# A change to a kernel

A Trainium2 kernel in Tile. Each change is traced through the code before it is run; then its result is given, and at the end why.

## The inputs

From the reference program:

~~~python
D_MODEL = 1024
BATCH = 1
SEQ = 256
DEPTH = 2
CHUNK = 64
HEAD_DIM = 64
ROT_DIM = HEAD_DIM // 4
ROPE_THETA = 500000.0
N_HEADS_A = 6
N_HEADS_B = 5
N_HEADS_C = 5
WIDTH_A = N_HEADS_A * HEAD_DIM
WIDTH_B = N_HEADS_B * HEAD_DIM
WIDTH_C = N_HEADS_C * HEAD_DIM
MIX_WIDTH = WIDTH_A + WIDTH_B + WIDTH_C
IDX_HEADS = 8
IDX_DIM = 64
TOPK_MAX = 256
PREV_CHUNKS = 8
BAND = (PREV_CHUNKS + 1) * CHUNK
REL_CLIP = 128
Q_BLOCK = 128
N_BRANCH = 3
FFN_HIDDEN = -(-8 * D_MODEL // (3 * 256)) * 256
RMS_EPS = 1e-6
FORGET_BIAS_LO = 2.0
FORGET_BIAS_HI = 6.0
SPLIT_SIZES = (WIDTH_A, WIDTH_A, WIDTH_A, IDX_HEADS * IDX_DIM, IDX_DIM, IDX_HEADS,
               3 * WIDTH_B, 3 * WIDTH_C, N_HEADS_C, N_BRANCH * D_MODEL)
IN_WIDTH = sum(SPLIT_SIZES)
N_MIXERS = 2
MOBA_HEADS = 16
MOBA_BLOCK = 256
MOBA_TOPK = 3
MOBA_Q_CHUNK = 32
DIL_GROUPS = ((128, 1), (512, 4), (2048, 16))
DIL_HEADS_PER_GROUP = 4
DIL_HEADS = DIL_HEADS_PER_GROUP * len(DIL_GROUPS)
DIL_BLOCK = 128
def setup_inputs(seed=0):
    out = dict(first_inputs(seed))
    for name, value in second_inputs(seed + 1).items():
        if name != "x":
            out[name + "_2"] = value
    return out
def setup_inputs(seed=0):
    import zlib
    import numpy as np
    out = dict(_drawn_inputs(seed))
    spreads = {}
    factors = {'ada_b': 3.32, 'norm1_g': 3.155}
    for name, (base, spread) in spreads.items():
        noise = np.random.default_rng([zlib.crc32(name.encode()), seed]).standard_normal(out[name].shape)
        drawn = base * np.exp(spread * noise) if base else spread * noise
        out[name] = __import__('jax').numpy.asarray(drawn.astype(out[name].dtype))
    for name, factor in factors.items():
        out[name] = (out[name] * factor).astype(out[name].dtype)
    return out
~~~

## The kernel

This version passes the check below. Parts that the changes do not touch are left out, as marked.

~~~python
import math
from contextlib import ExitStack
import numpy as np
import concourse.bacc as _bacc
import concourse.bass as bass
import concourse.bass_isa as bass_isa
import concourse.tile as _tile
from concourse import mybir
from concourse._compat import with_exitstack
from concourse.bass_utils import run_bass_kernel_spmd as _run
F32 = mybir.dt.float32
F32R = mybir.dt.float32r
# ... lines 13 to 15 left out
P = 128
D = 1024
KD = D // P
# ... lines 19 to 34 left out
O_KI = O_QI + 512
O_WI = O_KI + 64
O_B = O_WI + 8
O_C = O_B + 3 * WB
O_F = O_C + 3 * WC
O_G = O_F + HC
IN_WIDTH = O_G + 3 * D
def _cols(*spans):
    return np.concatenate([np.arange(a, b) for a, b in spans])
W_IN_BLOCKS = [
    _cols((O_QI, O_QI + 512)),
    _cols((O_KI, O_KI + 64), (O_KA, O_KA + WA), (O_WI, O_WI + 8), (O_F, O_F + HC)),
    _cols((O_QA, O_QA + WA)),
    _cols((O_VA, O_VA + WA)),
    _cols((O_B, O_B + WB), (O_B + WB, O_B + WB + 128)),
    _cols((O_B + WB + 128, O_B + 3 * WB)),
    _cols((O_C, O_C + WC), (O_C + WC, O_C + WC + 128)),
    _cols((O_C + WC + 128, O_C + 3 * WC)),
] + [_cols((O_G + 512 * i, O_G + 512 * (i + 1))) for i in range(6)]
START = (0, 1, 4)
W_IN_N = [len(b) + len(b) % 2 for b in W_IN_BLOCKS]
W_IN_OFF = np.concatenate([[0], np.cumsum(W_IN_N)]).tolist()
C_N1, C_N2, C_FG = 0, 16, 32
C_LMG, C_LMB, C_LPG, C_LPB = 40, 56, 72, 88
C_AB = 104
C_C = 120
C_INV = 128
N_COLS = 136
R_FG, R_LMG, R_LMB, R_LPG, R_LPB = 0, 1, 3, 5, 7
@with_exitstack
def tile_blocks(ctx, tc, x, pos, cols, rows, ada_b, ada_s, ada_w, w_s, w_in, b_in, rel, w_br, w_out,
                w_fi, w_fo, w_mq, w_mo, w_dq, w_do, w_pi, w_po, masks, ident, triu, rope2, out):
    nc = tc.nc
    PSUM = bass.MemoryType.PSUM
    ctx.enter_context(tc.manual_schedule())
    const = ctx.enter_context(tc.tile_pool(name="const", bufs=1))
    wpool = ctx.enter_context(tc.tile_pool(name="wpool", bufs=1))
    act = ctx.enter_context(tc.tile_pool(name="act", bufs=1))
    small = ctx.enter_context(tc.tile_pool(name="small", bufs=4))
    ps = ctx.enter_context(tc.tile_pool(name="ps", bufs=1, space=PSUM))
    uid = [0]
    def nm(s):
        uid[0] += 1
        return f"{s}_{uid[0]}"
    def acc_bank(name):
        return ps.tile([P, 512], F32, name=nm(name), tag="acc", bufs=4)
    def in_bank(name):
        return ps.tile([P, 512], F32, name=nm(name), tag="in", bufs=2)
    def tp_bank(name):
        return ps.tile([P, 512], F32, name=nm(name), tag="tp", bufs=2)
    def raw_tile(shape):
        return wpool.tile(shape, F32, name=nm("raw"), tag="raw", bufs=3)
    def whl_tile(shape, dt=F32R):
        return wpool.tile(shape, dt, name=nm("whl"), tag="whl", bufs=4)
    def b4(name):
        return act.tile([P, D], F32, name=nm(name), tag="b4", bufs=4)
    def kq(name, shape=None, dt=F32):
        return act.tile(shape or [P, 256], dt, name=nm(name), tag="kq", bufs=26)
    def pbuf(name):
        return act.tile([P, 512], F32, name=nm(name), tag="pb", bufs=4)
    def lgbuf(name):
        return act.tile([P, 384], F32, name=nm(name), tag="lg", bufs=8)
    def ga(name, shape=None, dt=F32):
        return act.tile(shape or [P, 512], dt, name=nm(name), tag="ga", bufs=8)
    def sm(name, w, bufs=4):
        return small.tile([P, w], F32, name=nm(name), tag=name, bufs=bufs)
    def flat(ap, off, kt, n):
        return ap[off:off + P * kt * n].rearrange("(p k n) -> p k n", p=P, k=kt)
    def mm3(bank, ah, al, wh, wl, start, stop):
        nc.tensor.matmul(bank, ah, wh, start=start, stop=False)
        nc.tensor.matmul(bank, ah, wl, start=False, stop=False)
        nc.tensor.matmul(bank, al, wh, start=False, stop=stop)
    def high(hi, src):
        nc.scalar.activation(hi, src, AF.Copy)
    def low(hi, lo, src):
        nc.vector.tensor_tensor(lo, src, hi.bitcast(F32), op=ALU.subtract)
    side = []
    due = []
    def later(n, f):
        due.append([n, f])
    def slot():
        ready = []
        for d in due:
            d[0] -= 1
            if d[0] <= 0:
                ready.append(d)
        for d in ready:
            due.remove(d)
            d[1]()
        for g in list(side):
            try:
                next(g)
            except StopIteration:
                side.remove(g)
        pump()
    def slots_until(done):
        while not done():
            slot()
    def split_later(hi, lo, src, then):
        high(hi, src)
        def f():
            low(hi, lo, src)
            then()
        later(1, f)
    groups = []
    weights = []
    num = dict(cursor=0, issued=0, taken=0, live=0, limit=4)
    def weight_parts(src, kt, n):
        w = {}
        weights.append(w)
        half = (kt + 1) // 2
        ks = (slice(0, half), slice(half, kt))
        def hi(i):
            if i == 0:
                num["live"] += 1
                w["raw"] = raw_tile([P, kt, n])
                nc.sync.dma_start(w["raw"], src)
                w["hl"] = whl_tile([P, 2, kt, n])
            high(w["hl"][:, 0, ks[i]], w["raw"][:, ks[i]])
        def lo(i):
            low(w["hl"][:, 0, ks[i]], w["hl"][:, 1, ks[i]], w["raw"][:, ks[i]])
            num["issued"] += i
        return hi, lo
    def weight_groups(specs):
        late = []
        for s in specs:
            if callable(s):
                groups.append((False, late + [s]))
                late = []
                continue
            hi, lo = weight_parts(*s)
            groups.append((True, [lambda hi=hi: hi(0)] + late))
            groups.append((False, [lambda hi=hi: hi(1), lambda lo=lo: lo(0)]))
            late = [lambda lo=lo: lo(1)]
        groups.append((False, late))
    def emit_group():
        if num["cursor"] >= len(groups):
            return False
        opens, fs = groups[num["cursor"]]
        if opens and num["live"] >= num["limit"]:
            if len(fs) < 2:
                return False
            fs.pop()()
            return True
        num["cursor"] += 1
        for f in fs:
            f()
        return True
    def pump():
        for _ in range(2):
            ahead = num["issued"] - num["taken"]
            if ahead >= AHEAD or not emit_group():
                return
            if ahead >= AHEAD - 1:
                return
    def take():
        while num["issued"] <= num["taken"]:
            assert emit_group()
        w = weights[num["taken"]]
        num["taken"] += 1
        return w["hl"][:, 0], w["hl"][:, 1]
    def release():
        num["live"] -= 1
    def wl(ap, off, kt, n):
        return flat(ap, off, kt, n), kt, n
    ada_res, ada_acc, acols = {}, {}, {}
    def ada_parts(l, s, g):
        st = {}
        def part(j):
            if j == 0:
                st["raw"] = raw_tile([P, 2, D])
                nc.sync.dma_start(st["raw"], flat(ada_w, ((l * 6 + s) * 4 + g) * P * 2 * D, 2, D))
                if g == 0:
                    ada_acc[(l, s)] = b4("adaacc")
            acc, src, k = ada_acc[(l, s)], st["raw"][:, j, :], 2 * g + j
            if k == 0:
                nc.vector.tensor_scalar(acc, src, cond[:, k:k + 1], None, op0=ALU.mult)
            else:
                nc.vector.scalar_tensor_tensor(acc, src, cond[:, k:k + 1], acc,
                                               op0=ALU.mult, op1=ALU.add)
            if k == KD - 1:
                later(1, lambda: ada_finish(l, s, acc))
        return [lambda: part(0), lambda: part(1)]
    def ada_finish(l, s, acc):
        nc.gpsimd.dma_start(acc[0:1, :], ada_b[l * 6 + s:l * 6 + s + 1, :], accum_op=ALU.add)
        nc.gpsimd.partition_all_reduce(acc, acc, channels=P, reduce_op=bass_isa.ReduceOp.add)
        if s in (2, 5):
            ada_res[(l, s)] = acc
            return
        v = acc.rearrange("p (k c) -> p k c", k=KD)
        nc.gpsimd.tensor_tensor(v, v, ident_sb.unsqueeze(1).broadcast_to([P, KD, P]), op=ALU.mult)
        def extract():
            col = sm("adacol", KD)
            nc.vector.tensor_reduce(col, v, mybir.AxisListType.X, ALU.add)
            ada_res[(l, s)] = col
        later(6, extract)
    def ada(l, s):
        slots_until(lambda: (l, s) in ada_res)
        return ada_res[(l, s)]
    def scale_col(l, s, gofs):
        if (l, s) not in acols:
            a = sm("acol", KD)
            nc.vector.tensor_scalar(a, ada(l, s), 1.0, None, op0=ALU.add)
# ... lines 238 to 249 stand in the diff
        return r
    def win_items(l, b):
        off = (l * W_IN_OFF[-1] + W_IN_OFF[b]) * D
        n = W_IN_N[b]
        return [wl(w_in, off + g * P * 4 * n, 4, n) for g in range(2)]
    def mixer_items(l):
        r = []
        for b in ([] if l == 0 else [0, 1, 4]) + [5, 2, 3, 6, 7]:
            r += win_items(l, b)
        for cb in range(2):
            for br in range(3):
                r += win_items(l, 8 + br * 2 + cb)
            for br in range(3):
                r.append(wl(w_br, ((l * 2 + cb) * 3 + br) * P * 3 * 512, 3, 512))
        return r + [wl(w_out, l * D * D + g * P * 4 * 512, 4, 512) for g in range(4)]
    def hidden_items(w1, w2, steps, per, base):
        total = steps * per
        r, done = [], 0
        for s in range(steps):
            r += [wl(w1, (base * steps + s) * D * 512 + g * P * 4 * 512, 4, 512) for g in range(2)]
            stop = total if s == steps - 1 else min(per * s, total - 3)
            if s >= 1 and stop > done:
                r += [wl(w2, (base * total + i) * P * 2 * D, 2, D) for i in range(done, stop)]
                done = stop
        return r
    def qkv_items(wq, npair, wo, kt):
        r = []
        for p in range(npair):
            r += [wl(wq, p * D * 384 + g * P * 4 * 384, 4, 384) for g in range(2)]
        return r + [wl(wo, g * P * kt * 512, kt, 512) for g in range(4)]
    hT = {}
    def new_hT(to):
        hi, lo = [act.tile([P, 2, KD, P], F32R, name=nm(z), tag=z, bufs=1) for z in ("hTh", "hTl")]
        for t in range(2):
            to[t] = hi[:, t], lo[:, t]
        return hi, lo
    def rstd_of(var, eps):
        r, r2 = sm("rstd", 1), sm("rstd2", 1)
        nc.vector.tensor_scalar(r, var, eps, None, op0=ALU.add)
        nc.gpsimd.tensor_tensor(r2, r, neghalf, op=ALU.pow)
        return r2
    def to_hT(t, g, y, a_col, s_col):
        if g == 0 and t == 0:
            new_hT(hT)
        hi, lo = hT[t]
        bank = tp_bank("tph")
        for j in range(4):
            k = 4 * g + j
            nc.tensor.transpose(bank[:, j * P:(j + 1) * P], y[:, k * P:(k + 1) * P], ident_sb)
        h = pbuf("hmod").rearrange("p (j c) -> p j c", j=4)
        for j in range(4):
            k = 4 * g + j
            src, a = bank[:, j * P:(j + 1) * P], a_col[:, k:k + 1]
            s = s_col[:, k:k + 1] if s_col is not None else None
# ... lines 304 to 312 left out
        high(hi[:, 4 * g:4 * g + 4, :], h)
        low(hi[:, 4 * g:4 * g + 4, :], lo[:, 4 * g:4 * g + 4, :], h)
    def load_row(r):
        row = b4("row")
        nc.scalar.dma_start(row, rows[r:r + 1, :].broadcast_to([P, D]))
        return row
    class RmsTail:
# ... lines 320 to 322 left out
        def partial(self, t, cb, bank):
            sl = slice(cb * 512, (cb + 1) * 512)
# ... lines 325 to 327 left out
            if t not in self.ss:
                self.ss[t] = sm("ss", 2)
                self.y[t] = b4("xn")
            nc.scalar.activation(self.y[t][:, sl], xt[t][:, sl], AF.Square, scale=1.0 / 32,
                                 accum_out=self.ss[t][:, cb:cb + 1])
        def finish(self, t):
# ... lines 334 to 337 left out
            for cb in range(2):
                sl = slice(cb * 512, (cb + 1) * 512)
# ... lines 340 to 347 left out
    class NormTail:
# ... lines 349 to 352 left out
        def partial(self, t, cb, bank):
            sl = slice(cb * 512, (cb + 1) * 512)
            if self.rows is None and self.final:
                self.rows = load_row(self.grow), load_row(self.brow)
            if t not in self.st:
                self.st[t] = small.tile([P, 2, 6], F32, name=nm("st"), tag="st", bufs=2)
# ... lines 359 to 361 left out
        def finish(self, t):
# ... lines 363 to 365 left out
            if self.final:
                g, b = self.rows
                for cb in range(2):
                    sl = slice(cb * 512, (cb + 1) * 512)
                    nc.vector.scalar_tensor_tensor(xt[t][:, sl], xt[t][:, sl], ag[:, 0:1], g[:, sl],
                                                   op0=ALU.subtract, op1=ALU.mult)
                for cb in range(2):
                    sl = slice(cb * 512, (cb + 1) * 512)
# ... lines 374 to 377 left out
            self.y[t] = b4("ln")
            for cb in range(2):
                sl = slice(cb * 512, (cb + 1) * 512)
                nc.vector.tensor_scalar(self.y[t][:, sl], xt[t][:, sl], ag[:, 0:1], r,
                                        op0=ALU.subtract, op1=ALU.mult)
# ... lines 383 to 401 left out
        at = {n - 3: [0], n - 2: [1]} if n > 4 else {n - 2: [0], n - 1: [1]}
# ... lines 403 to 412 left out
    def half(bank, t, gran, g, n):
        hh, hl = hT[t]
        wh, wlo = gran
        for j in range(4):
            k = 4 * g + j
            mm3(bank[:, 0:n], hh[:, k, :], hl[:, k, :], wh[:, j, :], wlo[:, j, :],
                k == 0, k == KD - 1)
# ... lines 420 to 447 left out
    def rope1_tables():
# ... lines 449 to 455 left out
        ang, kk, ab = [small.tile([P, 2, 8], F32, name=nm(z), tag=z, bufs=1)
# ... lines 457 to 460 left out
        nc.vector.tensor_scalar(kk, kk, magic, None, op0=ALU.subtract)
# ... lines 462 to 483 left out
    def rope16(view, t, nh):
        ab = kq("rab").rearrange("p (i h d) -> p i h d", i=2, d=16)
# ... lines 486 to 500 left out
    class Pair:
# ... lines 502 to 507 left out
        def done(self):
            self.count += 1
            if self.count == self.size:
                r = self.size * HD
                hi, lo = kq("oh", dt=F32R), kq("ol", dt=F32R)
                split_later(hi[0:r, :], lo[0:r, :], self.bank[0:r, 0:256],
                            lambda: self.sink((hi, lo, r)))
    def scores(q, k, extra=None):
        sc = in_bank("sc")
        for cs, qs, n in ((slice(0, P), slice(0, P), P), (slice(P, 384), slice(P, 256), 256)):
# ... lines 518 to 521 left out
    HALVES = ((0, slice(0, P)), (1, slice(P, 384)))
# ... lines 523 to 535 left out
    class Head:
# ... lines 537 to 539 left out
        def S(self):
# ... lines 541 to 547 left out
            else:
                nc.vector.tensor_tensor(nb, mx, fq, op=ALU.add)
                nc.vector.tensor_tensor(nb, fq, nb, op=ALU.subtract)
            self.sum = sm("sum", 2, 10)
            exp_head(self.lg, nb, self.sum)
        def N(self):
            r = sm("rc", 2, 8)
            nc.vector.reciprocal(r, self.sum)
# ... lines 556 to 570 left out
        live = []
# ... lines 572 to 592 left out
    def mixer(l, first):
        st, pbs, brows, unsig = {}, {}, {}, []
        fx = small.tile([P, 2, HC], F32, name=nm("fx"), tag="fx", bufs=2)
        wi = small.tile([P, 2, 8], F32, name=nm("wi"), tag="wi", bufs=2)
# ... lines 597 to 601 left out
        def v_and_bias():
            num["limit"] = 3
            both = whl_tile([P, 2 * D + HB * 384], F32)
            tb = both[:, 2 * D:].rearrange("p (h c) -> p h c", h=HB)
            nc.sync.dma_start(tb, rel[l])
            nc.gpsimd.tensor_tensor(tb, tb, masks_sb[:, 0:1, :].broadcast_to([P, HB, 384]),
                                    op=ALU.add)
            st["v"] = both[:, 0:2 * D].rearrange("p (t c) -> p t c", t=2)
            st["tb"] = tb
        def brow(b):
            n = W_IN_N[b]
            if b not in brows:
                brows[b] = act.tile([P, 512], F32, name=nm("brow"), tag="brow", bufs=2)
# ... lines 615 to 619 left out
        def post(b):
            def f(t, bank):
# ... lines 622 to 648 left out
                else:
# ... lines 650 to 652 left out
                    if "attended" in st:
                        later(2, sigmoids)
# ... lines 655 to 662 left out
        def tposes(order):
            for b in order:
                yield from wait(("post", b))
                yield
                if b == 0:
                    st["qi"] = dst = [kq("qi") for _ in range(4)]
                    jobs = [(col(b, P * p, P), P, dst[p], 1.0) for p in range(4)]
                elif b == 1:
                    dst = [kq("ki")] + [kq("ka") for _ in range(3)]
                    jobs = [(col(b, P * p, P), P, dst[p], 1.0) for p in range(4)]
                elif b == 2:
                    dst = [kq("qa") for _ in range(3)]
                    jobs = [(col(b, P * p, P), P, dst[p], 0.125) for p in range(3)]
                elif b in (4, 6):
                    qs, ks = [kq("qb") for _ in range(3)], [kq("kb") for _ in range(3)]
# ... lines 678 to 690 left out
        def index():
# ... lines 692 to 694 left out
            nc.gpsimd.tensor_copy(sidx, masks_sb[:, 0, :])
            for h in range(8):
                e = slice(h % 2 * HD, (h % 2 + 1) * HD)
# ... lines 698 to 704 left out
                later(1, add)
# ... lines 706 to 712 left out
                    nc.vector.match_replace(sidx[:, c], m8[t], sidx[:, c], TAKEN)
                yield
            nc.vector.tensor_scalar(sidx, sidx, -2.0e38, NEG, op0=ALU.is_gt, op1=ALU.mult)
            nc.vector.tensor_tensor(sidx, sidx, masks_sb[:, 0, :], op=ALU.add)
            st["sidx"] = sidx
        def forget():
            yield from wait("ct")
            lf, lm, fcs = [small.tile([P, 2, HC], F32, name=nm(z), tag=z, bufs=1)
                           for z in ("lf", "lm", "fcs")]
            nc.scalar.activation(lf, fx, AF.Abs)
            nc.scalar.activation(lf, lf, AF.Exp, scale=-1.0)
            nc.scalar.activation(lf, lf, AF.Ln, bias=1.0)
            nc.vector.tensor_scalar(lm, fx, 0.0, None, op0=ALU.min)
            yield
            nc.vector.tensor_tensor(lf, lm, lf, op=ALU.subtract)
            yield
            fps = tp_bank("fps")
            nc.tensor.matmul(fps[:, 0:HC], triu_sb, lf[:, 0, :], start=True, stop=True)
            nc.tensor.matmul(fps[:, HC:2 * HC], triu_sb, lf[:, 1, :], start=True, stop=False)
            nc.tensor.matmul(fps[:, HC:2 * HC], ones_sb, lf[:, 0, :], start=False, stop=True)
            nc.vector.tensor_copy(fcs, fps[:, 0:2 * HC])
            yield
            ftp = tp_bank("ftp")
            for t in range(2):
                nc.tensor.transpose(ftp[0:HC, t * P:(t + 1) * P], fcs[:, t, :], ident_sb)
            ft = kq("ft")[0:HC, :]
            nc.vector.tensor_scalar(ft, ftp[0:HC, 0:256], -1.0, None, op0=ALU.mult)
            yield
            st["f"] = (fcs, ft)
            st["c"] = st["ct"]
        ots = {0: [], 1: [], 2: []}
        heads = []
        def add_heads(br, nh, ready, qk, mask, voff, extra=None):
            pair = None
            for h in range(nh):
                if h % 2 == 0:
                    pair = Pair(min(2, nh - h), ots[br].append)
                e = slice(h % 2 * HD, (h % 2 + 1) * HD)
                vc = slice(voff + h * HD, voff + (h + 1) * HD)
                heads.append(Head(ready, lambda h=h, e=e: [z[h // 2][e, :] for z in qk()],
                                  lambda h=h: mask(h),
                                  lambda vc=vc: [st["v"][:, t, vc] for t in range(2)], pair, h % 2,
                                  (lambda h=h: extra(h)) if extra else None))
        add_heads(1, HB, lambda: "b" in st, lambda: st["b"], lambda h: st["tb"][:, h, :], VB)
        add_heads(0, HA, lambda: all(z in st for z in ("sidx", "qa", ("post", 3))),
                  lambda: (st["qa"], st["ka"]), lambda h: st["sidx"], VA)
        add_heads(2, HC, lambda: "c" in st, lambda: st["c"], lambda h: masks_sb[:, 1, :], VC,
                  lambda h: ((ident_sb[0:HC, h:h + 1].broadcast_to([HC, P]), st["f"][1]),
                             st["f"][0][:, :, h]))
        def attended():
            st["attended"] = True
        side.extend([tposes([0, 1, 4, 5, 2, 6, 7]), index(), forget(), pipeline(heads, attended)])
        def run(b):
            brow(b)
# ... lines 767 to 772 stand in the diff
        for b in (5, 2, 3, 6, 7):
            run(b)
        yt, yT = {}, {}
        def y_transposes(cb):
            for t in range(2):
                if not yT:
                    new_hT(yT)
                bank = tp_bank("tpy")
                for j in range(4):
                    k = 4 * cb + j
                    nc.tensor.transpose(bank[:, j * P:(j + 1) * P], yt[t][:, k * P:(k + 1) * P],
                                        ident_sb)
                hi, lo = [z[:, 4 * cb:4 * cb + 4, :] for z in yT[t]]
                src = bank.rearrange("p (k c) -> p k c", k=4)
                if cb == 0:
                    split_later(hi, lo, src, lambda: None)
                else:
                    high(hi, src)
                    low(hi, lo, src)
        for cb in range(2):
            sl = slice(cb * 512, (cb + 1) * 512)
            for br in range(3):
                run(8 + br * 2 + cb)
            if cb == 0:
                slots_until(lambda: "attended" in st and all(len(ots[z]) == 3 for z in range(3)))
                num["limit"] = 4
            sigmoids()
            for br in range(3):
                wh, wlo = take()
                for t in range(2):
                    bank = in_bank("br")
                    ts = slice(t * P, (t + 1) * P)
                    for k in range(3):
                        oh, ol, r = ots[br][k]
                        mm3(bank, oh[0:r, ts], ol[0:r, ts], wh[0:r, k, :], wlo[0:r, k, :],
                            k == 0, k == 2)
                    gt = st[("gate", 8 + br * 2 + cb, t)]
                    if br == 0:
                        if cb == 0:
                            yt[t] = b4("y")
                        nc.vector.tensor_tensor(yt[t][:, sl], bank, gt, op=ALU.mult)
                    else:
                        nc.vector.tensor_tensor(gt, bank, gt, op=ALU.mult)
                        nc.gpsimd.tensor_tensor(yt[t][:, sl], yt[t][:, sl], gt, op=ALU.add)
                    if t == 1:
                        release()
                    slot()
                if cb == 1 and br == 0:
                    y_transposes(0)
        tail = RmsTail(lambda: ada(l, 2), lambda: scale_col(l, 4, C_N2), lambda: ada(l, 3))
        out_proj(lambda t, k: (yT[t][0][:, k, :], yT[t][1][:, k, :]), 4, tail, 1,
                 lambda: y_transposes(1))
    def out_proj(src, kt, tail, early, before_late=None):
        banks = {}
# ... lines 827 to 857 left out
    def hidden(steps, per, activation, tail):
        accs, aT, outs = {}, {}, {}
        total = steps * per
        def out_unit(t, idx, cb):
# ... lines 862 to 865 left out
            sl = slice(cb * 512, (cb + 1) * 512)
# ... lines 867 to 870 left out
        def post(s):
            def f(t, bank):
                second = activation(bank)
                def job():
# ... lines 875 to 882 left out
                    if per == 1:
                        hl = ga("aT", [P, 2, kt, P], F32R)
                        hi, lo = hl[:, 0], hl[:, 1]
                    else:
                        hi, lo = ga("aTh", [P, kt, P], F32R), ga("aTl", [P, kt, P], F32R)
                    split_later(hi, lo, tb[:, 0:kt * P].rearrange("p (k c) -> p k c", k=kt),
                                lambda: aT.__setitem__((s, t), (hi, lo)))
# ... lines 890 to 922 left out
    def swiglu(bank):
        sg = kq("sg")
# ... lines 925 to 934 left out
    def qkv_stage(npair, kt, make_heads, tail):
        st, vv, ots = {}, {}, {}
        def post(p):
            pbs = {}
            def f(t, bank):
# ... lines 940 to 944 left out
                later(2, lambda: rope64(pb[:, 0:256].rearrange("p (h d) -> p h d", d=HD), t))
                if t == 1:
                    side.insert(0, job())
            def job():
                yield
                yield
                qT, kT = kq("q2"), kq("k2")
# ... lines 952 to 961 left out
    def moba_heads(st, vv, ots):
        heads = []
        for p in range(8):
            pair = Pair(2, lambda r, p=p: ots.__setitem__(p, r))
            for e in range(2):
                rws = slice(e * HD, (e + 1) * HD)
                heads.append(Head(lambda p=p: p in st, lambda p=p, rws=rws: [z[rws, :] for z in st[p]],
                                  lambda: masks_sb[:, 1, :],
                                  lambda p=p, rws=rws: [vv[p][:, t, rws] for t in range(2)], pair, e))
        return pipeline(heads)
    def dilated_heads(st, vv, ots):
        def s3(name):
            return small.tile([P, 3, 2], F32, name=nm(name), tag=name, bufs=4)
        def group(mx, lgs):
            mm, den, nb, dm, sums = sm("mm", 2), sm("den", 2), s3("nb3"), s3("dm"), s3("sm3")
            nc.vector.tensor_tensor(mm, mx[:, 0, :], mx[:, 1, :], op=ALU.max)
            nc.vector.tensor_tensor(mm, mm, mx[:, 2, :], op=ALU.max)
            nc.vector.tensor_scalar(nb, mx, -1.0, None, op0=ALU.mult)
            nc.vector.tensor_tensor(dm, mx, mm.unsqueeze(1).broadcast_to([P, 3, 2]), op=ALU.subtract)
            nc.scalar.activation(dm, dm, AF.Exp)
            for g in range(3):
                exp_head(lgs[g], nb[:, g, :], sums[:, g, :])
            yield
            nc.vector.tensor_tensor(sums, sums, dm, op=ALU.mult)
            nc.vector.tensor_tensor(den, sums[:, 0, :], sums[:, 1, :], op=ALU.add)
            nc.vector.tensor_tensor(den, den, sums[:, 2, :], op=ALU.add)
            nc.vector.reciprocal(den, den)
            nc.vector.tensor_tensor(dm, dm, den.unsqueeze(1).broadcast_to([P, 3, 2]), op=ALU.mult)
            for g in range(3):
                normalise(lgs[g], dm[:, g, :])
        for j in range(2):
            hs = {}
            mxs = [small.tile([P, 3, 2], F32, name=nm("mx3"), tag="mx3", bufs=4) for _ in range(2)]
            for g in range(3):
                while 3 * j + g not in st:
                    yield
                for e in range(2):
                    rws = slice(e * HD, (e + 1) * HD)
                    q, k = [z[rws, :] for z in st[3 * j + g]]
                    hs[(g, e)] = masked(scores(q, k), masks_sb[:, (0, 2, 3)[g], :], mxs[e][:, g, :])
                    yield
            for e in range(2):
                yield from group(mxs[e], [hs[(g, e)] for g in range(3)])
            yield
            live = []
            for g in range(3):
                p = 3 * j + g
                pair = Pair(2, lambda r, p=p: ots.__setitem__(p, r))
                old = live
                live = []
                for e in range(2):
                    rws = slice(e * HD, (e + 1) * HD)
                    h = Head(None, None, None,
                             lambda p=p, rws=rws: [vv[p][:, t, rws] for t in range(2)], pair, e)
                    h.lg = hs[(g, e)]
                    live.append(h)
                for h in old:
                    h.PV()
                for h in live:
                    h.TP()
                yield
            for h in live:
# ... lines 1024 to 1030 stand in the diff
            nc.sync.dma_start(raws[j], flat(ada_s, j * P * KD * 256, KD, 256))
        def w_dma(j):
            ws[j] = [raw_tile([P, n_s]), None]
            nc.sync.dma_start(ws[j][0], flat(w_s, j * P * n_s, 1, n_s)[:, 0, :])
        def w_hi(j):
# ... lines 1036 to 1043 stand in the diff
                acc, src = accs[j][k % 2], raws[j][:, k, :]
                if k < 2:
                    nc.vector.tensor_scalar(acc, src, cond[:, k:k + 1], None, op0=ALU.mult)
                else:
                    nc.vector.scalar_tensor_tensor(acc, src, cond[:, k:k + 1], acc,
                                                   op0=ALU.mult, op1=ALU.add)
        def modulate(j):
            bank = tp_bank("tps")
            for i in range(2):
                cs = slice(i * P, (i + 1) * P)
                for k in range(ADA_DVE, KD):
                    nc.tensor.matmul(bank[:, i:i + 1], raws[j][:, k, cs], cond[:, k:k + 1],
                                     start=k == ADA_DVE, stop=False)
                for a in range(2):
                    nc.tensor.matmul(bank[:, i:i + 1], accs[j][a][:, cs], ones_sb[:, 0:1],
                                     start=False, stop=a == 1)
            sa = sm("sa", 2)
            nc.vector.tensor_scalar(sa[:, 0:1], bank[:, 1:2],
                                    cols_sb[:, C_AB + KD + j:C_AB + KD + j + 1], 1.0,
                                    op0=ALU.add, op1=ALU.add)
            nc.vector.tensor_tensor(sa[:, 1:2], bank[:, 0:1], cols_sb[:, C_AB + j:C_AB + j + 1],
# ... lines 1065 to 1076 stand in the diff
            ada_dma(j)
            w_dma(j)
            if j == 0:
                ws[0][1] = whl_tile([P, 2, n_s])
        for t in range(2):
            y, ss = b4("xn0"), sm("ss", 2)
            nc.scalar.activation(y, xt[t], AF.Square, scale=1.0 / 32, accum_out=ss[:, 0:1])
            rs.append(rstd_of(ss[:, 0:1], RMS_EPS))
            xn.append(y)
        nc.vector.tensor_scalar(xn[0], xt[0], rs[0], None, op0=ALU.mult)
        nc.scalar.activation(xn[1], xt[1], AF.Copy, scale=rs[1])
        hi, lo = new_hT(hT)
        def x_transposes(j):
            if j % 4 == 0:
                xnT.append(b4("xnT").rearrange("p (j t c) -> p j t c", j=4, t=2))
            bank = tp_bank("tpx")
            for i in range(2):
                for t in range(2):
                    o = (2 * i + t) * P
                    nc.tensor.transpose(bank[:, o:o + P], xn[t][:, (j + i) * P:(j + i + 1) * P],
                                        ident_sb)
            nc.scalar.activation(xnT[-1][:, j % 4:j % 4 + 2, :, :], bank, AF.Copy)
        for i, b in enumerate(START):
            for t in range(2):
                bks[(b, t)] = acc_bank("win") if i < 2 else in_bank("win")
        ada_chunk(0)
        x_transposes(0)
# ... lines 1104 to 1110 stand in the diff
            if j + 2 < KD:
                ada_dma(j + 2)
                w_dma(j + 2)
            wh, wlo = ws[j][1][:, 0], ws[j][1][:, 1]
            o = 0
            for i, b in enumerate(START):
                n = W_IN_N[b]
# ... lines 1118 to 1143 stand in the diff
    ident_sb = const.tile([P, P], F32, name="ident_sb")
    xt = [act.tile([P, D], F32, name=f"x{t}", tag=f"x{t}") for t in range(2)]
    for t in range(2):
        nc.sync.dma_start(xt[t], x[t * P:(t + 1) * P, :])
    nc.scalar.dma_start(cols_sb, cols)
    nc.scalar.dma_start(pos_sb, pos)
    nc.scalar.dma_start(ident_sb, ident)
    masks_sb = const.tile([P, 4, 384], F32, name="masks_sb")
    triu_sb = const.tile([P, P], F32, name="triu_sb")
    rope1 = const.tile([P, 2, 32], F32, name="rope1")
    rope2_sb = const.tile([P, 2, 128], F32, name="rope2_sb")
    ones_sb = const.tile([P, P], F32, name="ones_sb")
    nc.gpsimd.memset(ones_sb, 1.0)
    neghalf = const.tile([P, 1], F32, name="neghalf")
    nc.gpsimd.memset(neghalf, -0.5)
    cond = const.tile([P, KD], F32, name="cond")
    tabled = sm("tabled", 1, 1)
    nc.scalar.activation(tabled, neghalf, AF.Silu)
# ... lines 1162 to 1168 stand in the diff
        + qkv_items(w_mq, 8, w_mo, 4) + hidden_items(w_pi, w_po, NM, 2, 0)
        + qkv_items(w_dq, 6, w_do, 3) + hidden_items(w_pi, w_po, NM, 2, 1))
    for l in range(DEPTH):
        mixer(l, l == 0)
        if l == 0:
            tail = RmsTail(lambda: ada(0, 5), lambda: scale_col(1, 1, C_N1), lambda: ada(1, 0))
        else:
            tail = RmsTail(lambda: ada(1, 5), lambda: cols_sb[:, C_FG:C_FG + KD], lambda: None, R_FG)
        hidden(NF, 1, swiglu, tail)
    nc.sync.dma_start(masks_sb[:, 0, :], masks[:, 2, :])
    nc.sync.dma_start(masks_sb[:, 2:4, :], masks[:, 3:5, :])
    nc.sync.dma_start(rope2_sb, rope2)
    def ln(gc, bc, gr, br, i, final=False):
        return NormTail(cols_sb[:, gc + i * KD:gc + (i + 1) * KD],
                        cols_sb[:, bc + i * KD:bc + (i + 1) * KD], gr + i, br + i, final)
    qkv_stage(8, 4, moba_heads, ln(C_LMG, C_LMB, R_LMG, R_LMB, 0))
    hidden(NM, 2, sq_relu, ln(C_LPG, C_LPB, R_LPG, R_LPB, 0))
    qkv_stage(6, 3, dilated_heads, ln(C_LMG, C_LMB, R_LMG, R_LMB, 1))
    hidden(NM, 2, sq_relu, ln(C_LPG, C_LPB, R_LPG, R_LPB, 1, True))
    while pending:
        pending.pop(0)()
def _granules(w, kt):
    k, n = w.shape
    return np.ascontiguousarray(w.reshape(k // (kt * P), kt, P, n).transpose(0, 2, 1, 3)).reshape(-1)
def _blocked(w, blocks, kt):
    parts = []
    for idx in blocks:
        b = w[:, idx]
        if b.shape[1] % 2:
            b = np.pad(b, ((0, 0), (0, 1)))
        parts.append(_granules(b, kt))
    return np.concatenate(parts)
def _col(v):
    return v.reshape(-1, P).T
def _constants():
    p = np.arange(P)[:, None]
    c = np.arange(P)[None, :]
    diag, past = p - c, p + P - c
    def m3(f):
        return np.concatenate([np.where(f(d), 0.0, NEG) for d in (diag, past, diag)], axis=1)
    chunk = np.where((c // 64) <= (p // 64), 0.0, NEG)
    masks = np.stack([
        np.concatenate([chunk, np.zeros((P, P)), chunk], axis=1),
        m3(lambda d: d >= 0),
        m3(lambda d: (d >= 0) & (d <= 128)),
        m3(lambda d: (d >= 0) & (d % 4 == 0)),
        m3(lambda d: (d >= 0) & (d % 16 == 0)),
    ], axis=1).astype(np.float32)
    ident = np.eye(P, dtype=np.float32)
    triu = np.triu(np.ones((P, P), np.float32))
    inv1 = np.float32(500000.0) ** (-np.arange(0, 16, 2, dtype=np.float32) / np.float32(16))
    inv1 = np.ascontiguousarray(np.broadcast_to(inv1.astype(np.float32), (P, 8)))
    inv2 = np.float32(1.0) / np.float32(10000.0) ** (np.arange(0, 64, 2, dtype=np.float32) / np.float32(64))
    ang = np.arange(256, dtype=np.float32)[:, None] * inv2[None, :].astype(np.float32)
    cs, sn = np.cos(ang), np.sin(ang)
    rope2 = np.concatenate([cs, cs, -sn, sn], axis=1).astype(np.float32)
    rope2 = np.ascontiguousarray(rope2.reshape(2, P, 128).transpose(1, 0, 2))
    return masks, ident, triu, inv1, rope2
# ... lines 1227 to 1231 left out
def kernel(**inputs):
    a = {k: np.asarray(v) for k, v in inputs.items()}
    def cat_layers(w, f):
        return np.concatenate([f(w[i]) for i in range(w.shape[0])])
    masks, ident, triu, inv, rope2 = _constants()
    cols = np.concatenate(
# ... lines 1238 to 1240 left out
        + [_col(a["ada_b"][0][:2 * D])] + [_col(a["c"][0])] + [inv], axis=1)
    rows = np.concatenate([a["final_g"][None], a["ln_mix_g_2"], a["ln_mix_b_2"],
                           a["ln_mlp_g_2"], a["ln_mlp_b_2"]], axis=0)
    ada_blocks = [np.arange(s * D, (s + 1) * D) for s in range(6)]
    ada_w = cat_layers(a["ada_w"], lambda w: _blocked(w, ada_blocks, 2))
    ada_s = _blocked(a["ada_w"][0], [_cols((j * P, (j + 1) * P), (D + j * P, D + (j + 1) * P))
                                     for j in range(KD)], KD)
    w_in = cat_layers(a["w_in"], lambda w: _blocked(w, W_IN_BLOCKS, 4))
    w_s = []
    for b in START:
        v = a["w_in"][0][:, W_IN_BLOCKS[b]]
        w_s.append(np.pad(v, ((0, 0), (0, 1))) if v.shape[1] % 2 else v)
    w_s = np.concatenate(w_s, axis=1).reshape(-1)
    b_parts = []
    for b in W_IN_BLOCKS:
        v = a["b_in"][:, b]
        b_parts.append(np.pad(v, ((0, 0), (0, 1))) if v.shape[1] % 2 else v)
# ... lines 1258 to 1264 left out
    def out_proj(w, kt):
        g = kt * P
        return np.concatenate([_granules(w[i * g:(i + 1) * g, cb * 512:(cb + 1) * 512], kt)
                               for i in range(w.shape[0] // g) for cb in range(2)])
# ... lines 1269 to 1273 left out
    w_fi = cat_layers(a["w_ffn_in"], lambda w: _blocked(w, ffn_blocks, 4))
    w_fo = cat_layers(a["w_ffn_out"], lambda w: _granules(w, 2))
# ... lines 1276 to 1286 left out
    arrays = dict(x=a["x"][0], pos=np.ascontiguousarray(a["positions"].reshape(2, P).T), cols=cols,
                  rows=rows, ada_b=a["ada_b"].reshape(12, D), ada_s=ada_s, ada_w=ada_w, w_s=w_s, w_in=w_in, b_in=b_in, rel=rel, w_br=w_br, w_out=w_out,
                  w_fi=w_fi, w_fo=w_fo, w_mq=w_mq, w_mo=w_mo, w_dq=w_dq, w_do=w_do, w_pi=w_pi,
                  w_po=w_po, masks=masks, ident=ident, triu=triu, rope2=rope2)
    arrays = {f"in_{k}": np.ascontiguousarray(v) for k, v in arrays.items()}
    nc = _bacc.Bacc("TRN2", target_bir_lowering=False, num_devices=1)
    aps = [nc.dram_tensor(k, v.shape, mybir.dt.from_np(v.dtype), kind="ExternalInput").ap()
           for k, v in arrays.items()]
    aps.append(nc.dram_tensor("out_0_dram", (256, D), F32, kind="ExternalOutput").ap())
# ... lines 1296 to 1298 left out
    return r.results[0]["out_0_dram"].reshape(1, 256, D)
~~~

## The check

Each version is built for the chip and then run in the instruction-level simulator with its race detector on. The run must end, and the outputs must be finite and agree with the reference within bounds. A version can fail by a data race, a semaphore race, a deadlock, NaN or inf, wrong values, a read of memory that it has not written, or a refusal by the build. The simulator fills memory that was never written with NaN and refuses most reads of bytes that still belong to an earlier tile. Tile gives a tile its slot at its first write; tiles of one tag take their slots in the order in which the code first writes them, while other ready work may be reordered; a deadlock over slots is found when the kernel is built.

## Change 1, to the kernel above

~~~diff
--- before.py
+++ after.py
@@ -238,12 +238,12 @@
             nc.vector.tensor_tensor(a, a, cols_sb[:, gofs + l * KD:gofs + (l + 1) * KD], op=ALU.mult)
             acols[(l, s)] = a
         return acols[(l, s)]
-    def with_ada(ws, sections, every):
+    def with_ada(ws, sections, every, skip=0):
         ads = [(l, s, g) for l, s in sections for g in range(4)]
         r = []
         for n, w in enumerate(ws):
             r.append(w)
-            if n % every == every - 1 and ads:
+            if n >= skip and n % every == every - 1 and ads:
                 r.extend(ada_parts(*ads.pop(0)))
         for a in ads:
             r.extend(ada_parts(*a))
@@ -767,6 +767,7 @@
             block(W_IN_N[b], [acc_bank("win") for _ in range(2)], post(b))
         if first:
             start({b: post(b) for b in START}, brow)
+            later(1, masks_dma)
         else:
             block_pair([W_IN_N[0], W_IN_N[1]], lambda: acc_bank("win"), [post(0), post(1)])
             run(4)
@@ -1024,7 +1025,7 @@
                 h.PV()
             yield
     def start(posts, brow):
-        n_s = sum(W_IN_N[b] for b in START)
+        n_s, cut = sum(W_IN_N[b] for b in START), W_IN_N[START[0]]
         raws, accs, ws, xn, xnT, bks = {}, {}, {}, [], [], {}
         def ada_dma(j):
             raws[j] = whl_tile([P, KD, 256], F32)
@@ -1036,8 +1037,8 @@
             if ws[j][1] is None:
                 ws[j][1] = whl_tile([P, 2, n_s])
             high(ws[j][1][:, 0], ws[j][0])
-        def w_lo(j):
-            low(ws[j][1][:, 0], ws[j][1][:, 1], ws[j][0])
+        def w_lo(j, c):
+            low(ws[j][1][:, 0, c], ws[j][1][:, 1, c], ws[j][0][:, c])
         def ada_chunk(j):
             accs[j] = [kq("sacc"), kq("sacc")]
             for k in range(ADA_DVE):
@@ -1065,12 +1066,16 @@
                                     op=ALU.add)
             nc.vector.tensor_tensor(sa[:, 0:1], sa[:, 0:1], cols_sb[:, C_N1 + j:C_N1 + j + 1],
                                     op=ALU.mult)
-            w_lo(j)
+            w_lo(j, slice(0, cut))
             h = kq("hs").rearrange("p (t c) -> p t c", t=2)
             nc.scalar.activation(h, xnT[j // 4][:, j % 4, :, :], AF.Identity, bias=sa[:, 1:2],
                                  scale=sa[:, 0:1])
             high(hi[:, :, j, :], h)
-            low(hi[:, :, j, :], lo[:, :, j, :], h)
+            nc.gpsimd.tensor_tensor(lo[:, :, j, :], h, hi[:, :, j, :].bitcast(F32),
+                                    op=ALU.subtract)
+            if j + 1 < KD:
+                ada_chunk(j + 1)
+            w_lo(j, slice(cut, n_s))
         rs = []
         tables = rope1_tables()
         for j in range(2):
@@ -1104,7 +1109,6 @@
         x_transposes(2)
         w_hi(0)
         modulate(0)
-        ada_chunk(1)
         for j in range(KD):
             if j + 1 < KD:
                 w_hi(j + 1)
@@ -1118,26 +1122,23 @@
                 for t in range(2):
                     mm3(bks[(b, t)][:, 0:n], hT[t][0][:, j, :], hT[t][1][:, j, :],
                         wh[:, o:o + n], wlo[:, o:o + n], j == 0, j == KD - 1)
+                    if j == KD - 1:
+                        posts[b](t, bks[(b, t)])
+                        if i == 0:
+                            pump()
                 o += n
                 if i == START_AT and j + 1 < KD:
                     modulate(j + 1)
-                    if j + 2 < KD:
-                        ada_chunk(j + 2)
             if j < 2:
                 x_transposes(4 + 2 * j)
-            if j == KD - 3:
-                nc.sync.dma_start(masks_sb[:, 0:2, :], masks[:, 0:2, :])
-                nc.sync.dma_start(triu_sb, triu)
             next(tables, None)
             if j == KD - 2:
                 for b in START[:2]:
                     brow(b)
-            if j >= KD - 2:
                 pump()
-                pump()
-        for b in START:
-            for t in range(2):
-                posts[b](t, bks[(b, t)])
+    def masks_dma():
+        nc.sync.dma_start(masks_sb[:, 0:2, :], masks[:, 0:2, :])
+        nc.sync.dma_start(triu_sb, triu)
     AHEAD, ADA_DVE, START_AT = 3, 7, 0
     cols_sb = const.tile([P, N_COLS], F32, name="cols_sb")
     pos_sb = const.tile([P, 2], I32, name="pos_sb")
@@ -1162,7 +1163,7 @@
     nc.scalar.activation(cond, cols_sb[:, C_C:C_C + KD], AF.Silu)
     NF, NM = FFN // 256, DFF // 512
     weight_groups(
-        with_ada(mixer_items(0), [(0, 2), (0, 3), (0, 4)], 2)
+        with_ada(mixer_items(0), [(0, 2), (0, 3), (0, 4)], 2, 6)
         + with_ada(hidden_items(w_fi, w_fo, NF, 1, 0), [(0, 5), (1, 0), (1, 1)], 2)
         + with_ada(mixer_items(1), [(1, 2), (1, 3), (1, 4)], 2)
         + with_ada(hidden_items(w_fi, w_fo, NF, 1, 1), [(1, 5)], 4)
~~~

### Trace

1. Hunks in order.
 - `with_ada` gains `skip`: it moves the points where `ada_parts` enter `groups` (tags `raw`, `b4`).
 - `mixer`: `later(1, masks_dma)` after `start`.
 - `cut = W_IN_N[0]` = 512; `n_s` = 512+462+448 = 1422.
 - `w_lo(j, c)` works on a column slice (tags `whl`, `raw`).
 - `modulate`: two `w_lo` pieces; the `lo` half of hT now goes to GpSimd; `ada_chunk(j + 1)` moves inside.
 - Both older `ada_chunk` calls are removed.
 - Posts move into the last j trip, with a `pump()` after each block 0 post; one pump at j=6.
 - The masks and triu DMAs move into `masks_dma`.
 - `with_ada(..., 2, 6)` for mixer 0.

2. Does `w_lo` cover all columns before its matmuls? `modulate(j)` writes 0:512 and 512:1422 before trip j. Trip j reads `wlo` from the same tile, and both pieces follow `w_hi(j)`. Coverage is full.

3. Is the GpSimd subtract legal? Inputs `h` and `hi.bitcast(F32)` and output `lo` are SBUF tiles of shape [P,2,128]; nothing is in PSUM. The Trainium skill's GPSIMD page rules out PSUM operands. Whether the builder objects to an F32R output there, the skill does not say; no printed line refuses it.

4. Does `ada_chunk` read loaded bytes? `modulate(0)` calls chunk 1, loaded by the j<2 preamble. `modulate(j+1)` in trip j calls chunk j+2, whose `ada_dma(j + 2)` is at the top of trip j. At j=6, `modulate(7)` calls none. All eight chunks are made, each once.

5. `whl` has 4 slots. In trip 0: raws1, ws0, ws1, raws2, since raws0 was last read in `modulate(0)`. At the end of trip 6 the pump opens w0. In trip 7 the two pumps open w1 and w2, so ws7, w0, w1, w2 make four. `raw` holds w0 to w2, each freed by its `lo`. This fits.

6. Are masks and tables written before they are read? No `slot()` is printed inside `start`, and `slot` runs due items before `side`, so `index` and `forget` follow `masks_dma`. The call of `v_and_bias` is left out. The posts now precede the eighth `next(tables, None)`; the yields of `rope1_tables` and the `rope16` call are also left out. Nothing is concluded from either.

7. The moved ada sections. Mixer 0 has 10 items for blocks 5, 2, 3, 6, 7, then 9 per cb (items 10–18 and 19–27), then 28–31. Twelve ada entries now follow n = 7, 9, ..., 29: section 2 at 7–13, section 3 at 15–21, section 4 at 23–29. Formerly they stood at 1–23. Could a `slots_until` starve? Section 4 is emitted before items 30 and 31 open, so it precedes the last `take()`; starvation does not arise.

8. Tag `b4` has `bufs=4`. What is live when section 4 starts?
 - Section 2's accumulator: `ada_res[(l, s)] = acc`, held for `ada(l, 2)` in the `RmsTail` after the branches.
 - `yt[0]`, `yt[1]`: made by `yt[t] = b4("y")` at item 16, read until `y_transposes(1)`.
 - Section 3's accumulator until `extract` reads it.
 That is four. Section 4's `b4("adaacc")` needs a fifth unless `extract` for section 3 has already been issued.

9. Slot count for that. After section 3's last part, `later(1, ...)` runs `ada_finish` one slot on, then `later(6, extract)` six more: seven slots in all.
 Before cb=0's branch weights, `slots_until` on "attended" leaves taken=16, and pumping reaches issued=19 (limit 3; the late `lo(1)` of item 18 is popped). Then, per slot:
 - take 16: s1 opens 19; s2 its second group.
 - take 17: s3 both ada groups of n=19; s4 opens 20.
 - take 18: s5 finishes 20, opens 21; s6 finishes 21.
 - take 19 (cb=1): s7 both ada groups of n=21, ending section 3; s8 opens 22.
 - take 20: s9 finishes 22, opens 23; s10 finishes 23.
 - take 21: s11 the group with `lo(1)` of 23 and `part(0)` of section 4.
 `ada_finish` runs at s8 and `extract` at s14. Section 4's first write comes at s11, three slots early.

10. The cb=1 spacing uses two slots per granule, but `block` is left out. With four slots per granule: s8 opens 22, s9 finishes it, s10 opens 23 and reaches ahead 3; after take 20, s11 finishes 23 and s12 carries `part(0)`. That still precedes s14. With one slot it comes earlier still. Only a much slower block would reverse the order.

11. Can another slot free up? `part(0)` is a `nc.vector.tensor_scalar` first write. `extract` is a `nc.vector.tensor_reduce` issued after it, and the Trainium skill's PSUM page calls VectorE's queue strict FIFO. Section 2's accumulator and both `yt` tiles are freed only in `RmsTail` and `y_transposes(1)`, past gate products on VectorE that also queue behind `part(0)`. The kernel enters `tc.manual_schedule()`, which keeps VectorE's instructions in the order written, so the write waits on a release that stands behind it.

12. Was this order harmless earlier? At the old positions section 4 began at n=17, already emitted while taken was 16 and before `yt` existed: section 2, section 3 and section 4 made three. The attention wait then ran `extract` before `yt` took the last two. Layer 1 keeps n=17–23 with `yt` at item 22, after section 3 (n=15) has drained. Only the `skip` of 6 pushes the section boundary into the life of both `yt` tiles.

13. Weighing: steps 2, 4, 5 and 7 close; steps 3 and 6 rest on unseen lines or builder rules. Step 11 is a wait cycle over the four `b4` slots, independent of data and found at build time before any read could go wrong. The remaining doubt is the unseen `block` spacing and how freely the scheduler could move `extract` ahead. The forecast is a deadlock over slots.

Verdict before the run: it deadlocks (chance of passing: 24 in 100).

### Result

The version deadlocked.

~~~text
DeadlockException: Deadlock detected!
Tile adaacc_452_2111 (needed by I-2112, InstTensorScalarPtr from kernel.py::211) is waiting for a slot of tag 'b4' of pool 'act' (bufs=4); all of that tag's slots are held by adaacc_172_937, adaacc_331_1579, y_424_1927, y_428_1943.
Tile raw_463_2188 (needed by I-2189, InstDMACopy from kernel.py::206) is waiting for a slot of tag 'raw' of pool 'wpool' (bufs=3); all of that tag's slots are held by raw_451_2109, raw_453_2126, raw_456_2146.
If the tiles on a line above must be live at the same time, raise bufs= for their tag or give some of them another tag.
  line 1297, in kernel: with _tile.TileContext(nc) as tc:
~~~

## Trying a fix

Steps 8 to 11 found it: `adaacc_452_2111` is section 4's accumulator, `adaacc_172_937` and `adaacc_331_1579` are sections 2 and 3, and `y_424_1927`, `y_428_1943` are both `yt`. The `raw` line follows, since `raw_451_2109` feeds I-2112. Making section 2, the long-held one, last supplies the slot.

~~~diff
--- before.py
+++ after.py
@@ -1164,5 +1164,5 @@
     NF, NM = FFN // 256, DFF // 512
     weight_groups(
-        with_ada(mixer_items(0), [(0, 2), (0, 3), (0, 4)], 2, 6)
+        with_ada(mixer_items(0), [(0, 3), (0, 4), (0, 2)], 2, 6)
         + with_ada(hidden_items(w_fi, w_fo, NF, 1, 0), [(0, 5), (1, 0), (1, 1)], 2)
         + with_ada(mixer_items(1), [(1, 2), (1, 3), (1, 4)], 2)
~~~

Section 3 ends at n=13 and is extracted before either `yt` is made. Sections 4 and 2 with both `yt` then make four `b4` tiles. The skip of 6 stays. Section 2 now ends at n=29, before item 30; `ada(0, 2)` likely finds it ready in the left-out `out_proj`, but a nested `slots_until` there could fail. Race or value faults that the deadlock hid are the larger risk. Chance of passing: 77 in 100.

The patched version passed the check.

The run confirms that putting section 2 last cures the fault for the check; it was not run on a chip. The skip of 6 and every hunk of the change stay. What is given up is slack: section 2's last parts now stand behind item 29, the second of the four weight items of the output projection whose tail reads that sum. The forecast's nested `slots_until` was a guess at left-out lines, and no such failure came. Layer 1 needs no such edit.

## Why change 1 failed

By the check's rule a tile takes its slot at its first write, and tiles of one tag are first written in code order. The first write of a fifth `b4` tile waits for a slot, and the `extract` that would free section 3's is issued behind that write on VectorE, whose instructions the kernel's `tc.manual_schedule()` keeps in the order written. The rule alone would let other ready work be moved ahead; the message shows section 3's slot still held. Before the change section 4 started at item 17, ahead of both `yt` tiles.

On a chip. The build stops while the instructions are being ordered, so no program exists and nothing reaches a chip.

The trace in hindsight. The forecast was right, and steps 8 to 11 decided it. Recounts hold: 1422 columns, entries at 7 to 29, `yt` at item 16 (22 in layer 1), issued 19 at taken 16, `extract` at s14 against s11 or s12.

Steps 9 and 10 rest on the left-out `block` for slots and releases per granule, and step 11 partly on left-out `RmsTail` lines. The result settles the doubt in step 13 about `extract` being moved ahead: it did not free a slot.

The patched version keeps the lines that steps 3 and 6 doubted, and it passed, so for this check the GpSimd subtract and the order of masks, tables and posts hold. The trace did not foresee the `raw` line, which likely follows from the same wait.

To carry over. When a change moves where tiles are first written, count the tag's holders at each new first write, including results kept for a late reader, and check whether the freeing instruction is issued behind that write on the same engine or depends, on any engine, on work that waits for it.
